# A change to a kernel

A Trainium2 kernel in raw Bass. Each change is traced through the code before it is run; then its result is given, and at the end why.

## The inputs

From the reference program:

~~~python
D_MODEL = 1024
BATCH = 1
SEQ = 1024
DEPTH = 2
GRID_W = 64
CTX_LEN = 256
EPS = 1e-6
NEG_INF = -1e30
HEAD_DIM = 64
N_Q_HEADS = (D_MODEL // 2) // HEAD_DIM
N_KV_HEADS = N_Q_HEADS // 4
Q_GROUP = N_Q_HEADS // N_KV_HEADS
WINDOW = 128
BLOCK = 128
ROPE_BASE = 10000.0
ATT_WIDTH = N_Q_HEADS * HEAD_DIM
KV_WIDTH = N_KV_HEADS * HEAD_DIM
GM_WIDTH = D_MODEL // 2
GM_GROUPS = 8
GM_GROUP_DIM = GM_WIDTH // GM_GROUPS
CHUNK = 128
Q_END = ATT_WIDTH
KV_END = Q_END + 2 * KV_WIDTH
IN_WIDTH = KV_END + 2 * GM_WIDTH
MIX_WIDTH = ATT_WIDTH + GM_WIDTH
POOL_SIZES = (2, 4, 8, 16)
POOL_GROUPS = len(POOL_SIZES)
POOL_GROUP_DIM = D_MODEL // POOL_GROUPS
D_FF_DENSE = 256 * ((8 * D_MODEL // 3 + 255) // 256)
N_EXPERTS = 8
TOP_K = 2
D_FF_EXPERT = 7 * D_MODEL // 2
N_EVEN = (DEPTH + 1) // 2
N_ODD = DEPTH // 2
kernel_name = "hybrid_window_gmlp_pool_moe_dit"
_drawn_inputs = setup_inputs
def setup_inputs(seed: int = 0) -> dict:
    key = jax.random.key(seed)
    ks = jax.random.split(key, 24)
    D = D_MODEL
    f32 = jnp.float32
    nrm = lambda k, shp, s: jax.random.normal(k, shp, f32) * s
    return {
        "x": nrm(ks[0], (BATCH, SEQ, D), 1.0),
        "c": nrm(ks[1], (BATCH, D), 1.0),
        "ctx": nrm(ks[2], (BATCH, CTX_LEN, D), 1.0),
        "c_ctx": nrm(ks[3], (D,), 1.0),
        "w_ada": nrm(ks[4], (DEPTH, D, 6 * D), D ** -0.5),
        "b_ada": nrm(ks[5], (DEPTH, 6 * D), 0.02),
        "w_in": nrm(ks[6], (N_EVEN, D, IN_WIDTH), D ** -0.5),
        "attn_sink": nrm(ks[7], (N_EVEN, N_Q_HEADS), 1.0),
        "gm_gain": 1.0 + nrm(ks[8], (N_EVEN, GM_WIDTH), 0.1),
        "gm_w_s": nrm(ks[9], (N_EVEN, GM_GROUPS, CHUNK, CHUNK), CHUNK ** -0.5),
        "gm_b_s": 1.0 + nrm(ks[10], (N_EVEN, GM_GROUPS, CHUNK), 0.1),
        "w_out": nrm(ks[11], (N_EVEN, MIX_WIDTH, D), MIX_WIDTH ** -0.5),
        "ffn_w_gate": nrm(ks[12], (N_EVEN, D, D_FF_DENSE), D ** -0.5),
        "ffn_w_up": nrm(ks[13], (N_EVEN, D, D_FF_DENSE), D ** -0.5),
        "ffn_w_down": nrm(ks[14], (N_EVEN, D_FF_DENSE, D), D_FF_DENSE ** -0.5),
        "pool_w": nrm(ks[15], (N_ODD, POOL_GROUPS, POOL_GROUP_DIM, POOL_GROUP_DIM), POOL_GROUP_DIM ** -0.5),
        "pool_scale": 1.0 + nrm(ks[16], (N_ODD, D), 0.1),
        "router_w": nrm(ks[17], (N_ODD, D, N_EXPERTS), D ** -0.5),
        "moe_w_gate": nrm(ks[18], (N_ODD, N_EXPERTS, D, D_FF_EXPERT), D ** -0.5),
        "moe_w_up": nrm(ks[19], (N_ODD, N_EXPERTS, D, D_FF_EXPERT), D ** -0.5),
        "moe_w_down": nrm(ks[20], (N_ODD, N_EXPERTS, D_FF_EXPERT, D), D_FF_EXPERT ** -0.5),
        "final_gain": 1.0 + nrm(ks[21], (D,), 0.1),
    }
def setup_inputs(seed=0):
    import zlib
    import numpy as np
    out = dict(_drawn_inputs(seed))
    spreads = {}
    factors = {'attn_sink': 31.127}
    for name, (base, spread) in spreads.items():
        noise = np.random.default_rng([zlib.crc32(name.encode()), seed]).standard_normal(out[name].shape)
        drawn = base * np.exp(spread * noise) if base else spread * noise
        out[name] = __import__('jax').numpy.asarray(drawn.astype(out[name].dtype))
    for name, factor in factors.items():
        out[name] = (out[name] * factor).astype(out[name].dtype)
    return out
~~~

## The kernel

This version passes the check below. Parts that the changes do not touch are left out, as marked.

~~~python
from contextlib import ExitStack
import numpy as np
import concourse.bass as bass
from concourse import mybir
P = 128
D = 1024
SEQ = 1024
CTX_LEN = 256
DEPTH = 2
GRID_W = 64
EPS = 1e-6
NEG_INF = -1e30
HEAD = 64
Q_HEADS = D // 2 // HEAD
# ... lines 15 to 26 left out
KD = D // P
TX = SEQ // P
TC = CTX_LEN // P
CHUNK_FF = 256
FB = CHUNK_FF // P
TOKENS = 512
TILES_PASS = TOKENS // P
# ... lines 34 to 39 left out
def constants():
# ... lines 41 to 52 left out
    for g, w in enumerate(POOL_SIZES):
        for i in range(SEQ):
            lo, hi = max(i - w // 2, 0), min(i + (w - 1 - w // 2), SEQ - 1) + 1
# ... lines 56 to 71 left out
    def sem(name):
        used.append(nc.alloc_semaphore(f"{phase}_{name}"))
        return used[-1]
    ctx.callback(clear)
    return sem
def modulation_phase(nc, mod, dram, keep):
    F, R = mybir.dt.float32, mybir.dt.float32r
    ACT, ALU = mybir.ActivationFunctionType, mybir.AluOpType
    ctx = ExitStack()
    with ctx:
        def sb(n, s, d=F):
            return ctx.enter_context(nc.sbuf_tensor(f"mod_{n}", s, d))
# ... lines 84 to 88 left out
        sem = phase_semaphores(nc, ctx, "mod")
# ... lines 90 to 106 left out
        small_ld, x_ld = sem("small_ld"), [sem(f"x_ld{i}") for i in range(3)]
# ... lines 108 to 111 left out
        turned, whole, rounded, split = sem("turned"), sem("whole"), sem("rounded"), sem("split")
# ... lines 113 to 173 left out
        def _(act):
# ... lines 175 to 184 left out
            for t in range(TX + TC):
                act.activation(x_sb[:, t, :], x_sb[:, t, :], ACT.Copy, scale=rstd[:, t:t + 1]).then_inc(normed, 1)
            act.wait_ge(col_out, CHUNKS)
            i = 0
            for first, tiles, col in GROUPS:
                w = tiles * P
                for k in range(KD):
                    act.wait_ge(turned, i + 1)
                    if i >= 2:
                        act.wait_ge(split, i - 1)
# ... lines 195 to 198 left out
                    act.activation(keep["x_hi"][:, k, first * P:first * P + w], x_full[:, i % 2, 0:w], ACT.Copy)\
                       .then_inc(rounded, 1)
                    i += 1
        @block.vector
        def _(dve):
# ... lines 204 to 231 left out
            for first, tiles, _ in GROUPS:
                for k in range(KD):
                    dve.wait_ge(rounded, i + 1)
                    here = slice(first * P, (first + tiles) * P)
                    dve.tensor_tensor(keep["x_lo"][:, k, here], x_full[:, i % 2, 0:tiles * P],
                                      keep["x_hi"][:, k, here].bitcast(F), ALU.subtract).then_inc(split, 1)
                    i += 1
def projection_phase(nc, w_in, dram, keep):
    F, R = mybir.dt.float32, mybir.dt.float32r
    ACT, ALU = mybir.ActivationFunctionType, mybir.AluOpType
    ctx = ExitStack()
    with ctx:
        def sb(n, s, d=F):
            return ctx.enter_context(nc.sbuf_tensor(f"proj_{n}", s, d))
# ... lines 246 to 250 left out
        sem = phase_semaphores(nc, ctx, "proj")
        W = 256
        raw = [sb(f"raw{i}", [P, KD, W]) for i in range(2)]
# ... lines 254 to 264 left out
        rounded, split, mm, turned, turned_out, ready, chain, squared = (
            sem(n) for n in ("rounded", "split", "mm", "turned", "turned_out", "ready", "chain", "squared"))
# ... lines 267 to 275 left out
        def _(sp):
            rows = w_in.rearrange("a (k p) f -> p (a k) f", p=P)
            for i, piece in enumerate(PIECES):
                if i >= 2:
                    sp.wait_ge(split, i - 1)
# ... lines 281 to 297 left out
        def _(pe):
# ... lines 299 to 308 left out
            for u, (i, t) in enumerate(UNITS):
                pe.wait_ge(split, i + 1)
# ... lines 311 to 324 left out
        def _(act):
            def round_piece(i):
# ... lines 327 to 329 left out
                act.activation(w_hi[i % 2][:, :, :], raw[i % 2][:, :, :], ACT.Copy).then_inc(rounded, 1)
            def copy_turned(u):
# ... lines 332 to 334 left out
                if piece[0] == "q":
                    to = keep["q_t"][:, 2 * int(piece[1]):2 * int(piece[1]) + 2, t * P:(t + 1) * P]
                    act.activation(to, turn_ps[i % 2][:, :, :], ACT.Copy, scale=float(HEAD) ** -0.5).then_inc(turned_out, 1)
                else:
                    act.activation(keep["k_t"][:, t * P:(t + 1) * P], turn_ps[i % 2][:, 0, :], ACT.Copy).then_inc(turned_out, 1)
# ... lines 340 to 359 left out
        def _(dve):
# ... lines 361 to 365 left out
            def rest(i):
                dve.wait_ge(rounded, i + 1)
                dve.tensor_tensor(w_lo[i % 2][:, :, :], raw[i % 2][:, :, :], w_hi[i % 2][:, :, :].bitcast(F), ALU.subtract)\
                   .then_inc(split, 1)
# ... lines 370 to 385 left out
            for u, (i, t) in enumerate(UNITS):
# ... lines 387 to 397 left out
                if PIECES[i] != "kv":
                    rotate(u, t, 4, to[:, :]).then_inc(ready, 1)
                    dve.wait_ge(ready, n + 1)
                    dve.sem_inc(left["dve"], 1)
# ... lines 402 to 410 left out
def attention_phase(nc, sink, w_ada, dram, keep):
    F = mybir.dt.float32
    ACT, ALU, AX = mybir.ActivationFunctionType, mybir.AluOpType, mybir.AxisListType
    ctx = ExitStack()
    with ctx:
        def sb(n, s, d=F):
            return ctx.enter_context(nc.sbuf_tensor(f"att_{n}", s, d))
# ... lines 418 to 422 left out
        sem = phase_semaphores(nc, ctx, "att")
# ... lines 424 to 453 left out
        def place(h):
            side = h // (Q_HEADS // 2)
# ... lines 456 to 481 left out
        def _(pe):
# ... lines 483 to 509 left out
            def value(g, quarter):
                n, h = STEPS[g * GROUP]
                first, last, _ = band(n)
                side = h // (Q_HEADS // 2)
                cols = slice(side * HEAD, (side + 1) * HEAD)
# ... lines 515 to 594 left out
        def _(act):
# ... lines 596 to 619 left out
            def copy_turned(s):
# ... lines 621 to 626 left out
                act.activation(prob_t[g % 2][:, 0:(last - first) // P, h, :],
                               near_t[:, 0:last - first].rearrange("p (a q) -> p a q", q=P), ACT.Copy).then_inc(near_copied, 1)
# ... lines 629 to 639 left out
def modulation_rest_phase(nc, b_ada, w_out, dram, keep):
    F = mybir.dt.float32
    ACT, ALU = mybir.ActivationFunctionType, mybir.AluOpType
    ctx = ExitStack()
    with ctx:
        def sb(n, s):
            return ctx.enter_context(nc.sbuf_tensor(f"rest_{n}", s, F))
        sem = phase_semaphores(nc, ctx, "rest")
# ... lines 648 to 657 left out
        KB = 2
        BLOCKS = KD // KB
        raw = [sb(f"raw{i}", [P, KB, D]) for i in range(2)]
        raw_ld, rounded, split = [sem(f"raw_ld{i}") for i in range(2)], sem("rounded"), sem("split")
        block = ctx.enter_context(nc.Block())
        @block.sync
        def _(sp):
# ... lines 665 to 672 left out
            for b in range(BLOCKS):
                if b >= 2:
                    sp.wait_ge(split, b - 1)
                sp.dma_start(raw[b % 2][:, :, :], blocks[:, b * KB:(b + 1) * KB, :]).then_inc(raw_ld[b % 2], 16)
# ... lines 677 to 695 left out
        def _(act):
            for b in range(BLOCKS):
                act.wait_ge(raw_ld[b % 2], 16 * (b // 2 + 1))
                act.activation(keep["w_out_hi"][:, b * KB:(b + 1) * KB, :], raw[b % 2][:, :, :], ACT.Copy).then_inc(rounded, 1)
        @block.vector
        def _(dve):
# ... lines 702 to 709 left out
            for b in range(BLOCKS):
                dve.wait_ge(rounded, b + 1)
                dve.tensor_tensor(keep["w_out_lo"][:, b * KB:(b + 1) * KB, :], raw[b % 2][:, :, :],
                                  keep["w_out_hi"][:, b * KB:(b + 1) * KB, :].bitcast(F), ALU.subtract).then_inc(split, 1)
            dve.wait_ge(col_mm, 1)
            for at, i in enumerate(columns):
                layer, vec = REST_VECTORS[i]
                cols = keep["ffn_cols"] if layer == 0 else keep["moe_cols"]
                slot, added = {3: (1, 0.0), 4: (0, 1.0), 5: (2, 0.0)}[vec]
                dve.scalar_tensor_tensor(cols[:, slot, :], col_ps[:, at, :], added, col_bias[:, at, :], ALU.add, ALU.add)
def mixer_output_phase(nc, gm, dram, keep):
    F, R = mybir.dt.float32, mybir.dt.float32r
    ACT, ALU = mybir.ActivationFunctionType, mybir.AluOpType
    ctx = ExitStack()
    with ctx:
        def sb(n, s, d=F):
            return ctx.enter_context(nc.sbuf_tensor(f"mix_{n}", s, d))
# ... lines 727 to 731 left out
        sem = phase_semaphores(nc, ctx, "mix")
# ... lines 733 to 751 left out
        ld, x_ld = sem("ld"), [sem(f"x_ld{i}") for i in range(2)]
# ... lines 753 to 765 left out
        def _(sp):
# ... lines 767 to 769 left out
            for t in range(TX):
                if t >= 2:
                    sp.wait_ge(x_ok, t - 1)
                sp.dma_start(x_in[t % 2][:, :], x_tiles[t]).then_inc(x_ld[t % 2], 16)
# ... lines 774 to 782 left out
        def _(pe):
# ... lines 784 to 803 left out
            def project(t):
# ... lines 805 to 807 left out
                for half in range(2):
                    bank = y_ps[2 * (t % 2) + half]
                    cols = slice(half * 512, (half + 1) * 512)
# ... lines 811 to 821 left out
        def _(act):
            for i in range(2):
                act.wait_ge(w_turned, i + 1)
                act.activation(w_s_t[:, 4 * i:4 * i + 4, :], turn_ps[i][:, :, :], ACT.Copy).then_inc(w_copied, 1)
# ... lines 826 to 835 left out
            def norm(t):
# ... lines 837 to 845 left out
                act.activation(x_norm[t % 2][:, :], x_new[t % 2][:, :], ACT.Copy, scale=srstd[:, t:t + 1]).then_inc(x_normed, 1)
# ... lines 847 to 852 left out
        def _(dve):
# ... lines 854 to 867 left out
            def gate(g):
                cols = slice(g * HEAD, (g + 1) * HEAD)
# ... lines 870 to 872 left out
            def rest_cat(t):
                for half in range(2):
                    dve.wait_ge(cat_rounded, 2 * t + half + 1)
                    dve.tensor_tensor(cat_lo[t % 2][:, 4 * half:4 * half + 4, :], by_feature(t, half),
                                      cat_hi[t % 2][:, 4 * half:4 * half + 4, :].bitcast(F), ALU.subtract).then_inc(cat_split, 1)
            def add(t):
                dve.wait_ge(y_mm, t + 1)
                if t:
                    dve.wait_ge(x_ok, t)
                for half in range(2):
                    x = dve.tensor_tensor(gated[:, half * 512:(half + 1) * 512], y_ps[2 * (t % 2) + half][:, :],
                                          keep["gate0"][:, half * 512:(half + 1) * 512], ALU.mult)
                x.then_inc(y_read, 1)
                dve.wait_ge(y_read, t + 1)
                dve.wait_ge(x_ld[t % 2], 16 * (t // 2 + 1))
                if t >= 2:
                    dve.wait_ge(x_st[t % 2], 32 * (t // 2))
                    dve.wait_ge(x_normed, t - 1)
                dve.tensor_tensor(x_new[t % 2][:, :], gated[:, :], x_in[t % 2][:, :], ALU.add).then_inc(x_ok, 1)
# ... lines 892 to 906 left out
def pool_phase(nc, pool_w, pool_scale, ident, dram):
    F = mybir.dt.float32
    ACT, ALU = mybir.ActivationFunctionType, mybir.AluOpType
    ctx = ExitStack()
    with ctx:
        def sb(n, s, d=F):
            return ctx.enter_context(nc.sbuf_tensor(f"pool_{n}", s, d))
# ... lines 914 to 918 left out
        sem = phase_semaphores(nc, ctx, "pool")
        G = len(POOL_SIZES)
        GD = D // G
# ... lines 922 to 971 left out
        def _(pe):
            def difference(t):
# ... lines 974 to 977 left out
                for g in range(G):
                    cols = slice(g * GD, (g + 1) * GD)
# ... lines 980 to 1016 left out
        def _(act):
# ... lines 1018 to 1037 left out
            def norm(t):
# ... lines 1039 to 1043 left out
                act.activation(x_norm[t % 2][:, :], x[:, t, :], ACT.Copy, scale=rstd[:, TX + t:TX + t + 1]).then_inc(normed, 1)
# ... lines 1045 to 1056 left out
        def _(dve):
# ... lines 1058 to 1079 left out
            for t in range(TX):
# ... lines 1081 to 1083 left out
                for half in range(2):
                    cols = slice(half * 512, (half + 1) * 512)
# ... lines 1086 to 1091 left out
def routing_phase(nc, router_w, dram, keep):
    F, I = mybir.dt.float32, mybir.dt.int32
    ACT, ALU, AX = mybir.ActivationFunctionType, mybir.AluOpType, mybir.AxisListType
    ctx = ExitStack()
    with ctx:
        def sb(n, s, d=F):
            return ctx.enter_context(nc.sbuf_tensor(f"route_{n}", s, d))
# ... lines 1099 to 1103 left out
        sem = phase_semaphores(nc, ctx, "route")
        E = N_EXPERTS
        router = sb("router", [P, KD, E])
        before = sb("before", [P, P])
        ones = sb("ones", [P, P])
        expert_of = sb("expert_of", [P, E])
# ... lines 1110 to 1118 left out
        either = sb("either", [P, TX, E])
# ... lines 1120 to 1142 left out
        x_ld = [sem(f"x_ld{g}") for g in range(2)]
# ... lines 1144 to 1149 left out
        def _(sp):
            for g in range(2):
                sp.dma_start(x[:, 4 * g:4 * g + 4, :], dram["xn"][g * TOKENS:(g + 1) * TOKENS, :].rearrange("(t p) d -> p t d", p=P))\
                  .then_inc(x_ld[g], 16)
            for to, name in ((before[:, :], "before"), (ones[:, :], "ones"), (keep["tokens"][:, :], "tokens")):
                sp.dma_start(to, dram[name]).then_inc(ld, 16)
            sp.dma_start(expert_of[:, :], dram["count_up"][0:E].partition_broadcast(P)).then_inc(ld, 16)
# ... lines 1157 to 1167 left out
        def _(pe):
# ... lines 1169 to 1176 left out
            for g in range(2):
                pe.wait_ge(x_ld[g], 16)
# ... lines 1179 to 1207 left out
        def _(dve):
# ... lines 1209 to 1233 left out
            dve.tensor_tensor(gap[:, :], best[:, :, 1], best[:, :, 0], ALU.subtract).then_inc(gap_ok, 1)
# ... lines 1235 to 1287 left out
def output_phase(nc, final_gain, dram, keep, out):
    F = mybir.dt.float32
    ACT, ALU = mybir.ActivationFunctionType, mybir.AluOpType
    ctx = ExitStack()
    with ctx:
        def sb(n, s, d=F):
            return ctx.enter_context(nc.sbuf_tensor(f"out_{n}", s, d))
        sem = phase_semaphores(nc, ctx, "out")
# ... lines 1296 to 1303 left out
        x_ld = [sem(f"x_ld{t}") for t in range(TX)]
# ... lines 1305 to 1308 left out
        def _(sp):
            sp.dma_start(gain[:, :], final_gain.partition_broadcast(P)).then_inc(ld, 16)
            for t in range(TX):
                sp.dma_start(x[:, t, :], dram["x3"][t * P:(t + 1) * P, :]).then_inc(x_ld[t], 16)
# ... lines 1313 to 1334 left out
        def _(dve):
            def add(t):
                dve.wait_ge(x_ld[t], 16)
                dve.wait_ge(y_ld[t], 16 * TOP_K)
                for i in range(TOP_K):
                    dve.scalar_tensor_tensor(x[:, t, :], y[:, t, i, :], keep["weight"][:, i, t:t + 1], x[:, t, :],
                                             ALU.mult, ALU.add).then_inc(chain if i == 0 else x_ok, 1)
                    if i == 0:
                        dve.wait_ge(chain, t + 1)
# ... lines 1344 to 1359 left out
def expert_mlp_phase(nc, name, shape, weights, columns, ident, rows_of, y_rows, table, prepare=None, gate_row=None):
    F, R = mybir.dt.float32, mybir.dt.float32r
    ACT, ALU, AX = mybir.ActivationFunctionType, mybir.AluOpType, mybir.AxisListType
    passes, C = shape
    gate_w, up_w, down_w = weights
    ctx = ExitStack()
    with ctx:
        def sb(n, s, d=F):
# ... lines 1368 to 1383 stand in the diff
        x_full = h_full
        h = [sb(f"h{i}", [P, FB, 2, TOKENS], R) for i in range(2)]
        y_t = sb("y_t", [P, KD, TOKENS])
        y_out = sb("y_out", [P, 2, D])
        g_ps = [ps(f"g{f}") for f in range(FB)]
# ... lines 1389 to 1395 stand in the diff
        x_turned, x_rounded, x_whole, x_split = (sem(n) for n in ("x_t", "x_rnd", "x_wh", "x_spl"))
        g_done, u_done, silu_done, h_whole, h_rounded, h_split = (sem(n) for n in ("g_mm", "u_mm", "silu", "h_wh", "h_rnd", "h_spl"))
        halves_added, y_whole = sem("halves"), sem("y_wh")
        y_done, y_added, y_turned, y_left, y_right = (sem(n) for n in ("y_mm", "y_add", "y_t2", "y_l", "y_r"))
        gate_loaded = sem("gate_ld") if table is not None else None
        gate_all = y_t[:, 0:2, :].rearrange("p a b -> p (a b)")
        def few(width):
            return table is not None and width == P
        W0, U0, X0, H0, Y0, A0, T0, O0 = 1, 2 * FB, KD, FB, 2 * KD, 4, KD, TILES_PASS
        block = ctx.enter_context(nc.Block())
        def each_pass(eng, body):
# ... lines 1407 to 1410 left out
            with eng.Fori(0, passes) as p:
# ... lines 1412 to 1458 left out
        def parity(p, c):
            return (c if table is not None else p * C + c) % 2
        def chunk_pairs(eng, p, first, last, body):
            pairs = (last - first + 1) // 2
            with eng.Fori(0, pairs) as i:
                body(2 * i + first, parity(p, first))
                body(2 * i + first + 1, parity(p, first + 1))
            for c in range(first + 2 * pairs, last + 1):
                body(c, parity(p, c))
        @block.sync
        def _(sp):
            def pick(w, expert, lo_row, rows, lo_col, cols):
# ... lines 1471 to 1512 stand in the diff
                    rows_of(pool, p, t, x_rows[:, t, :]).then_inc(x_loaded, 16)
# ... lines 1514 to 1521 stand in the diff
            each_pass(pool, one_pass)
        @block.tensor
        def _(pe):
            pe.sem_inc(u_done, U0)
            pe.sem_inc(y_done, Y0)
            def turn_rows(p, k):
                if k == 0:
                    pe.wait_ge(x_loaded, (p + 1) * TILES_PASS * 16)
# ... lines 1530 to 1545 left out
            def hidden(p, c, par, width, narrow):
# ... lines 1547 to 1549 left out
                for f in range(FB):
                    for bank, w_hi, w_lo, split, freed, done in (
                            (g_ps[f], g_hi[par], g_lo[par], g_split, silu_done, g_done),
                            (u_ps[f], u_hi[par], u_lo[par], u_split, h_whole, u_done)):
                        if f == 0:
                            pe.wait_ge(split, n + W0 + 1)
# ... lines 1556 to 1560 left out
            def down(p, c, par, width, narrow, ready_next=False):
# ... lines 1562 to 1567 left out
                pe.wait_ge(d_split, n + W0 + 1)
                pe.wait_ge(h_split, (n + 1) * FB + H0)
                for db in range(KD):
                    if ready_next and db < KD - 4:
                        turn_rows(p + 1, db + 4)
                    pe.wait_ge(y_added, n * KD + db - 3 + A0)
                    for f in range(FB):
                        wh, wl = (w[:, f, db * P:(db + 1) * P] for w in (d_hi[par], d_lo[par]))
                        last = product(y_ps[db % 4], wh, wl, h[par][:, f, :, :], width, narrow, f == 0, f == FB - 1)
                    last.then_inc(y_done, 1)
# ... lines 1578 to 1591 left out
            def hidden_few(p, c, par, first, count):
                n = p * C + c
                early = type(c) is int and c < 2
                if first == 0:
                    if early and c == 0:
                        pe.wait_ge(x_split, (p + 1) * KD + 2)
                    pe.wait_ge(g_split, n + W0 + 1)
                    pe.wait_ge(u_split, n + W0 + 1)
# ... lines 1600 to 1607 left out
                if first + count == KD:
                    last.then_inc(u_done, FB)
# ... lines 1610 to 1617 left out
            def down_few(p, c, par):
# ... lines 1619 to 1623 left out
                pe.wait_ge(d_split, n + W0 + 1)
# ... lines 1625 to 1628 left out
                for half in range(2):
                    cols = slice(half * 512, (half + 1) * 512)
                    for f in range(FB):
# ... lines 1632 to 1634 left out
                        pe.matmul(y_ps[half][:, :], hh, d_hi[par][:, f, cols], start=first and f == 0, stop=False)
                        pe.matmul(y_ps[half][:, :], hh, d_lo[par][:, f, cols], start=False, stop=False)
                        last = pe.matmul(y_ps[half][:, :], hl, d_hi[par][:, f, cols], start=False, stop=final and f == FB - 1)
                last.then_inc(y_done, KD)
            def pass_of_few(p):
                def step(c, par):
                    hidden_few(p, c, par, 0, KD // 2)
                    turn_few(p, c - 1, 1 - par)
                    hidden_few(p, c, par, KD // 2, KD // 2)
                    down_few(p, c - 1, 1 - par)
                hidden_few(p, 0, parity(p, 0), 0, KD)
                step(1, parity(p, 1))
                chunk_pairs(pe, p, 2, C - 1, step)
                turn_few(p, C - 1, parity(p, C - 1))
                down_few(p, C - 1, parity(p, C - 1))
                pe.sem_inc(y_turned, KD)
            def one_pass(p, width, narrow):
# ... lines 1652 to 1654 left out
                hidden(p, 0, parity(p, 0), width, narrow)
                def step(c, par):
                    hidden(p, c, par, width, narrow)
                    down(p, c - 1, 1 - par, width, narrow)
                chunk_pairs(pe, p, 1, C - 1, step)
                down(p, C - 1, parity(p, C - 1), width, narrow, has_next(p))
                turn_result(p, width)
            for k in range(KD):
                turn_rows(0, k)
            each_width(pe, "pe", one_pass)
        @block.scalar
        def _(act):
            act.sem_inc(silu_done, H0)
            act.sem_inc(y_left, O0)
            for i in range(2):
# ... lines 1670 to 1677 stand in the diff
            def round_u(p, c, par):
                n = p * C + c
                round_up(n, par, raw_u, u_hi, u_loaded, u_rounded, u_done, (n - 1) * FB + U0)
            def round_d(p, c, par):
                n = p * C + c
                round_up(n, par, raw_d, d_hi, d_loaded, d_rounded, y_done, (n - 1) * KD + Y0)
            def silu(p, c, f, width, narrow):
# ... lines 1685 to 1693 left out
            def round_hidden(p, c, par, f, width):
                n = p * C + c
                act.wait_ge(h_whole, n * FB + f + 1 + H0)
                act.wait_ge(y_done, (n - 1) * KD + Y0)
                act.activation(h[par][:, f, 0, 0:width], h_full[:, f, 0:width], ACT.Copy).then_inc(h_rounded, 1)
            def ready_tokens(p):
                act.wait_ge(u_done, p * C * FB + U0)
                act.wait_ge(h_split, p * C * FB + H0)
                for k in range(KD):
# ... lines 1703 to 1707 left out
                    act.activation(x[:, k, 0, :], x_full[:, k % 2, :], ACT.Copy).then_inc(x_rounded, 1)
            def silu_few(p, c, par):
                act.wait_ge(u_done, (p * C + c + 1) * FB + U0)
                act.activation(h_full[:, par, 0:CHUNK_FF], g_ps[par][:, 0:CHUNK_FF], ACT.Silu).then_inc(silu_done, FB)
            def round_few(p, c, par):
                n = p * C + c
                act.wait_ge(g_done, (n + 1) * FB)
                act.wait_ge(y_done, (n - 1) * KD + Y0)
                act.activation(h[par][:, :, 0, 0:P], u_ps[par][:, 0:CHUNK_FF].rearrange("p (f q) -> p f q", f=FB), ACT.Copy)\
                   .then_inc(h_rounded, FB)
# ... lines 1718 to 1731 stand in the diff
                act.dma_start(y_rows(p, 0), y_out[:, 0, :]).then_inc(y_stored[0], 16)
                for t in range(1, TILES_PASS):
                    act.wait_ge(y_stored[t % 2], (p * (TILES_PASS // 2) + t // 2 + 1) * 16)
                    act.sem_inc(y_stored[t % 2], 16)
            def one_pass(p, width, narrow):
                if few(width):
                    pass_of_few(p)
                    return
                if table is not None:
                    act.sem_inc(gate_loaded, 16)
                def step(c, par, round_next=True):
                    if round_next:
                        round_g(p, c + 1, 1 - par)
                    silu(p, c, 0, width, narrow)
                    if round_next:
                        round_u(p, c + 1, 1 - par)
                    round_hidden(p, c, par, 0, width)
                    silu(p, c, 1, width, narrow)
                    round_hidden(p, c, par, 1, width)
                    round_d(p, c, par)
                chunk_pairs(act, p, 0, C - 2, step)
                step(C - 1, parity(p, C - 1), has_next(p))
# ... lines 1754 to 1756 left out
                for t in range(TILES_PASS):
                    if t < tiles:
                        act.wait_ge(y_turned, p * KD + 2 * t + 1 + T0)
                        act.wait_ge(y_stored[t % 2], (p * (TILES_PASS // 2) + t // 2 + 1) * 16)
                        act.activation(y_out[:, t % 2, 0:D // 2], y_ps[2 * t % 4][:, :], ACT.Copy)\
# ... lines 1762 to 1765 left out
                    else:
                        act.wait_ge(y_stored[t % 2], (p * (TILES_PASS // 2) + t // 2 + 1) * 16)
                        act.sem_inc(y_stored[t % 2], 16)
            if table is None:
                ready_tokens(0)
            round_g(0, 0, 0)
# ... lines 1772 to 1778 left out
            act.sem_inc(all_stored, 1)
        @block.vector
        def _(dve):
            if table is not None:
                dve.memset(y_t[:, :, :], 0.0).then_inc(y_added, A0)
                dve.wait_ge(y_added, A0)
            else:
# ... lines 1786 to 1791 stand in the diff
            dve.sem_inc(y_right, O0)
# ... lines 1793 to 1803 stand in the diff
                n = p * C + c
                dve.wait_ge(g_done, n * FB + f + 1)
                dve.wait_ge(h_split, n * FB + f - FB + 1 + H0)
                add_halves(h_full[:, f, 0:width], g_ps[f], width)
            def add_up(p, c, f, width):
                dve.wait_ge(u_done, (p * C + c) * FB + f + 1 + U0)
                add_halves(h_full[:, f, TOKENS // 2:TOKENS // 2 + width], u_ps[f], width)
            def whole(p, c, f, width, narrow):
# ... lines 1812 to 1817 left out
                dve.wait_ge(u_done, n * FB + f + 1 + U0)
                dve.tensor_tensor(h_full[:, f, 0:width], h_full[:, f, 0:width], up, ALU.mult)\
                   .then_inc(h_whole, 1)
            def rest_hidden(p, c, par, f, width):
                n = p * C + c
                dve.wait_ge(h_rounded, n * FB + f + 1)
                dve.tensor_tensor(h[par][:, f, 1, 0:width], h_full[:, f, 0:width], h[par][:, f, 0, 0:width].bitcast(F),
                                  ALU.subtract).then_inc(h_split, 1)
            def add(p, c, db, cols, first=False):
                n = p * C + c
                dve.wait_ge(y_done, n * KD + db + 1 + Y0)
                gate = columns[:, 2, db:db + 1]
                if first:
                    dve.tensor_scalar(y_t[:, db, 0:cols], y_ps[db % 4][:, 0:cols], gate, None, ALU.mult)\
                       .then_inc(y_added, 1)
                else:
                    dve.wait_ge(y_added, (n - 1) * KD + db + 1 + A0)
                    dve.scalar_tensor_tensor(y_t[:, db, 0:cols], y_ps[db % 4][:, 0:cols], gate,
                                             y_t[:, db, 0:cols], ALU.mult, ALU.add).then_inc(y_added, 1)
            def split_tokens(p, k):
                dve.wait_ge(x_rounded, p * KD + k + 1)
                dve.tensor_tensor(x[:, k, 1, :], x_full[:, k % 2, :], x[:, k, 0, :].bitcast(F),
                                  ALU.subtract).then_inc(x_split, 1)
            def whole_few(p, c, par):
                n = p * C + c
                dve.wait_ge(silu_done, (n + 1) * FB + H0)
                gated = h_full[:, par, 0:CHUNK_FF]
                dve.tensor_tensor(gated, gated, g_ps[par][:, CHUNK_FF:2 * CHUNK_FF], ALU.mult).then_inc(h_whole, FB)
            def rest_few(p, c, par):
                dve.wait_ge(h_rounded, (p * C + c + 1) * FB)
                dve.tensor_tensor(h[par][:, :, 1, 0:P], u_ps[par][:, 0:CHUNK_FF].rearrange("p (f q) -> p f q", f=FB),
                                  h[par][:, :, 0, 0:P].bitcast(F), ALU.subtract).then_inc(h_split, FB)
            def pass_of_few(p):
                dve.sem_inc(halves_added, 2 * C * FB)
                def step(c, par):
# ... lines 1853 to 1858 stand in the diff
                    split_tokens(p + 1, k)
                dve.wait_ge(y_done, (p + 1) * C * KD + Y0)
                dve.wait_ge(gate_loaded, (p + 1) * 16)
                dve.wait_ge(y_stored[0], (p * (TILES_PASS // 2) + 1) * 16)
                for half in range(2):
                    cols = slice(half * 512, (half + 1) * 512)
                    last = dve.tensor_tensor(y_out[:, 0, cols], y_ps[half][:, :], gate_all[:, cols], ALU.mult)
                last.then_inc(y_right, TILES_PASS)
                dve.sem_inc(y_added, C * KD)
                dve.sem_inc(y_whole, 1)
            def one_pass(p, width, narrow):
# ... lines 1870 to 1872 left out
                cols = 2 * width if narrow else width
                if not narrow and table is not None:
                    dve.sem_inc(halves_added, 2 * C * FB)
                def step(c, par, share=2, rest_next=True):
                    if narrow:
                        add_gate(p, c, 0, width)
                    if rest_next:
                        rest_g(p, c + 1, 1 - par)
                    if narrow:
                        add_up(p, c, 0, width)
                    whole(p, c, 0, width, narrow)
                    if narrow:
                        add_gate(p, c, 1, width)
                        rest_hidden(p, c, par, 0, width)
                    if rest_next:
                        rest_u(p, c + 1, 1 - par)
                    if narrow:
                        add_up(p, c, 1, width)
                    else:
                        rest_hidden(p, c, par, 0, width)
                    whole(p, c, 1, width, narrow)
                    if share == 1:
                        dve.wait_ge(y_turned, p * KD + T0)
                    if share:
                        for db in range(2):
# ... lines 1898 to 1904 stand in the diff
                chunk_pairs(dve, p, 2, C - 2, step)
                step(C - 1, parity(p, C - 1), 2, has_next(p))
                if has_next(p):
                    split_tokens(p + 1, 0)
                    split_tokens(p + 1, 1)
                for db in range(KD):
                    if has_next(p) and db + 2 < KD:
                        split_tokens(p + 1, db + 2)
                    add(p, C - 1, db, cols)
                if narrow:
                    dve.wait_ge(y_added, (p + 1) * C * KD + A0)
                    dve.tensor_tensor(y_t[:, :, 0:width], y_t[:, :, 0:width], y_t[:, :, width:cols], ALU.add)\
                       .then_inc(y_whole, 1)
                else:
                    dve.wait_ge(y_added, (p + 1) * C * KD + A0)
                    dve.sem_inc(y_whole, 1)
# ... lines 1921 to 1935 left out
def backbone(nc, a, tables, out):
    F, R, I = mybir.dt.float32, mybir.dt.float32r, mybir.dt.int32
# ... lines 1938 to 1942 left out
    with outer:
        outer.enter_context(nc.allow_non_contiguous_dma(reason="small vectors and tables, one number to a partition"))
        def sb(stack, n, s, d=F):
            return stack.enter_context(nc.sbuf_tensor(n, s, d))
# ... lines 1947 to 1962 left out
        with left:
# ... lines 1964 to 1966 left out
            with right:
                with tokens_side:
                    for name in ("x_hi", "x_lo"):
                        keep[name] = tokens_side.enter_context(nc.sbuf_tensor(name, [P, KD, SEQ + CTX_LEN], R))
# ... lines 1971 to 2001 left out
        def slot_tile(pool, p, t, to):
            pool.tensor_copy(keep["token_now"][:, t:t + 1], keep["token_of"][:, bass.ds(p * TILES_PASS + t, 1)]).then_inc(picked, 1)
            pool.wait_ge(picked, p * TILES_PASS + t + 1)
            pool.sem_inc(gathered, 1)
# ... lines 2006 to 2029 left out
~~~

## The check

Each version is built for the chip and then run in the instruction-level simulator with its race detector on. The run must end, and the outputs must be finite and agree with the reference within bounds. A version can fail by a data race, a semaphore race, a deadlock, NaN or inf, wrong values, a read of memory that it has not written, or a refusal by the build. The simulator fills memory that was never written with NaN and refuses most reads of bytes that still belong to an earlier tile. The race detector takes semaphore waits and drains, with what follows from them, as order. Queue order serves between TensorE's matmuls and transposes, except in the row-tile case below; on another engine it does not order a compute instruction's write after an earlier compute instruction's read, whatever the distance. It also counts as data races, when nothing orders them, two engines on one PSUM bank and 32-partition quadrant, reads included; two matmuls from different row tiles of one tiling mode into one bank and quadrant; and two Pool instructions in which different Q7 cores both read or both write the same 16 partitions, the cores being counted from each operand's start partition. A wait on an engine's compute instruction covers its earlier compute instructions. Most reads of SBUF or PSUM bytes last written under another tensor's name are refused, padding included.

## Change 1, to the kernel above

~~~diff
--- before.py
+++ after.py
@@ -1368,16 +1368,17 @@
             return ctx.enter_context(nc.sbuf_tensor(f"{name}_{n}", s, d))
         def ps(n):
             return ctx.enter_context(nc.psum_tensor(f"{name}_{n}", [P, TOKENS], F))
+        def in_place(n, s):
+            raw = nc.alloc_sbuf_tensor_at(f"{name}_raw_{n}", s, F, offset=nc.sbuf_base)
+            return sb(n, s, R), raw
         sem = phase_semaphores(nc, ctx, name)
-        raw_g = sb("raw_g", [P, KD, CHUNK_FF])
-        raw_u = sb("raw_u", [P, KD, CHUNK_FF])
-        raw_d = sb("raw_d", [P, FB, D])
         gu_hi = [sb(f"gu_hi{i}", [P, KD, 2, CHUNK_FF], R) for i in range(2)]
-        gu_lo = [sb(f"gu_lo{i}", [P, KD, 2, CHUNK_FF], R) for i in range(2)]
+        gu_lo, raw_gu = zip(*(in_place(f"gu_lo{i}", [P, KD, 2, CHUNK_FF]) for i in range(2)))
         g_hi, u_hi = ([w[:, :, side, :] for w in gu_hi] for side in range(2))
         g_lo, u_lo = ([w[:, :, side, :] for w in gu_lo] for side in range(2))
+        raw_g, raw_u = ([w[:, :, side, :] for w in raw_gu] for side in range(2))
         d_hi = [sb(f"d_hi{i}", [P, FB, D], R) for i in range(2)]
-        d_lo = [sb(f"d_lo{i}", [P, FB, D], R) for i in range(2)]
+        d_lo, raw_d = zip(*(in_place(f"d_lo{i}", [P, FB, D]) for i in range(2)))
         x_rows = sb("x_rows", [P, TILES_PASS, D])
         x = sb("x", [P, KD, 2, TOKENS], R)
         h_full = sb("h_full", [P, FB, TOKENS])
@@ -1389,7 +1390,8 @@
         u_ps = [ps(f"u{f}") for f in range(FB)]
         y_ps = [ps(f"y{i}") for i in range(4)]
         x_ps = [g_ps[0], u_ps[0], g_ps[1], u_ps[1]]
-        g_loaded, u_loaded, d_loaded, x_loaded, all_stored = (sem(n) for n in ("g_ld", "u_ld", "d_ld", "x_ld", "all_st"))
+        g_loaded, u_loaded, d_loaded = ([sem(f"{n}_ld{i}") for i in range(2)] for n in "gud")
+        x_loaded, all_stored = (sem(n) for n in ("x_ld", "all_st"))
         y_stored = [sem(f"y_st{i}") for i in range(2)]
         g_rounded, u_rounded, d_rounded = (sem(n) for n in ("g_rnd", "u_rnd", "d_rnd"))
         g_split, u_split, d_split = (sem(n) for n in ("g_spl", "u_spl", "d_spl"))
@@ -1471,42 +1473,37 @@
                 if table is None:
                     return w[0, bass.ds(lo_row, rows), bass.ds(lo_col, cols)]
                 return w[bass.ds(expert, 1), bass.ds(lo_row, rows), bass.ds(lo_col, cols)].rearrange("a r c -> (a r) c")
-            def load_in(p, c, expert):
+            def load_in(p, c, par, expert):
                 n = p * C + c
-                sp.wait_ge(g_split, n + W0)
-                sp.dma_start(raw_g[:, :, :], pick(gate_w, expert, 0, D, c * CHUNK_FF, CHUNK_FF)
-                             .rearrange("(k p) f -> p k f", p=P)).then_inc(g_loaded, 16)
-                sp.wait_ge(u_split, n + W0)
-                sp.dma_start(raw_u[:, :, :], pick(up_w, expert, 0, D, c * CHUNK_FF, CHUNK_FF)
-                             .rearrange("(k p) f -> p k f", p=P)).then_inc(u_loaded, 16)
-            def load_down(p, c, expert):
-                sp.wait_ge(d_split, p * C + c + W0)
-                sp.dma_start(raw_d[:, :, :], pick(down_w, expert, c * CHUNK_FF, CHUNK_FF, 0, D)
-                             .rearrange("(b p) d -> p b d", p=P)).then_inc(d_loaded, 16)
+                sp.wait_ge(u_done, (n - 1) * FB + U0)
+                sp.dma_start(raw_g[par][:, :, :], pick(gate_w, expert, 0, D, c * CHUNK_FF, CHUNK_FF)
+                             .rearrange("(k p) f -> p k f", p=P)).then_inc(g_loaded[par], 16)
+                sp.dma_start(raw_u[par][:, :, :], pick(up_w, expert, 0, D, c * CHUNK_FF, CHUNK_FF)
+                             .rearrange("(k p) f -> p k f", p=P)).then_inc(u_loaded[par], 16)
+            def load_down(p, c, par, expert):
+                sp.wait_ge(y_done, (p * C + c - 1) * KD + Y0)
+                sp.dma_start(raw_d[par][:, :, :], pick(down_w, expert, c * CHUNK_FF, CHUNK_FF, 0, D)
+                             .rearrange("(b p) d -> p b d", p=P)).then_inc(d_loaded[par], 16)
             def expert_of(p):
                 if table is None:
                     return 0
                 return sp.value_load(table[0:1, 0, bass.ds(p, 1)], min_val=0, max_val=gate_w.shape[0] - 1)
             def one_pass(p):
                 expert = expert_of(p)
-                with sp.Fori(1, C) as c:
-                    load_in(p, c, expert)
-                    load_down(p, c - 1, expert)
+                def step(c, par):
+                    load_in(p, c, par, expert)
+                    load_down(p, c - 1, 1 - par, expert)
+                chunk_pairs(sp, p, 1, C - 1, step)
                 if has_next(p):
-                    load_in(p + 1, 0, expert_of(p + 1))
-                load_down(p, C - 1, expert)
+                    load_in(p + 1, 0, parity(p + 1, 0), expert_of(p + 1))
+                load_down(p, C - 1, parity(p, C - 1), expert)
             if table is None:
                 sp.wait_ge(x_loaded, TILES_PASS * 16)
-            load_in(0, 0, expert_of(0))
+            load_in(0, 0, 0, expert_of(0))
             each_pass(sp, one_pass)
         @block.gpsimd
         def _(pool):
             pool.sem_inc(x_turned, X0)
-            def rest_d(p, c, par):
-                n = p * C + c
-                pool.wait_ge(d_rounded, n + 1)
-                pool.tensor_tensor(d_lo[par][:, :, :], raw_d[:, :, :], d_hi[par][:, :, :].bitcast(F), ALU.subtract)\
-                    .then_inc(d_split, 1)
             def fetch(p):
                 pool.wait_ge(x_turned, p * KD + X0)
                 for t in range(TILES_PASS):
@@ -1514,8 +1511,6 @@
             def one_pass(p):
                 if has_next(p):
                     fetch(p + 1)
-                chunk_pairs(pool, p, 0, C - 1, lambda c, par: rest_d(p, c, par))
-            pool.sem_inc(d_split, W0)
             if prepare:
                 prepare(pool)
             fetch(0)
@@ -1670,8 +1665,8 @@
                 act.sem_inc(y_stored[i], 16)
             def round_up(n, par, raw, hi, loaded, rounded, freed, count):
                 act.wait_ge(freed, count)
-                act.wait_ge(loaded, (n + 1) * 16)
-                act.activation(hi[par][:, :, :], raw[:, :, :], ACT.Copy).then_inc(rounded, 1)
+                act.wait_ge(loaded[par], (n - par) * 8 + 16)
+                act.activation(hi[par][:, :, :], raw[par][:, :, :], ACT.Copy).then_inc(rounded, 1)
             def round_g(p, c, par):
                 n = p * C + c
                 round_up(n, par, raw_g, g_hi, g_loaded, g_rounded, u_done, (n - 1) * FB + U0)
@@ -1718,14 +1713,16 @@
             def pass_of_few(p):
                 act.wait_ge(y_turned, p * KD + T0)
                 act.dma_start(gate_all, gate_row.partition_broadcast(P)).then_inc(gate_loaded, 16)
-                def step(c, par):
-                    round_g(p, c + 1, 1 - par)
+                def step(c, par, round_next=True):
                     silu_few(p, c, par)
                     round_u(p, c + 1, 1 - par)
+                    round_d(p, c, par)
                     round_few(p, c, par)
-                    round_d(p, c, par)
+                    if round_next:
+                        round_g(p, c + 2, par)
+                round_g(p, 1, parity(p, 1))
                 chunk_pairs(act, p, 0, C - 2, step)
-                step(C - 1, parity(p, C - 1))
+                step(C - 1, parity(p, C - 1), False)
                 ready_tokens(p + 1)
                 act.wait_ge(y_right, (p + 1) * TILES_PASS + O0)
                 act.sem_inc(y_left, TILES_PASS)
@@ -1786,6 +1783,7 @@
                 dve.sem_inc(y_added, A0)
             dve.sem_inc(g_split, W0)
             dve.sem_inc(u_split, W0)
+            dve.sem_inc(d_split, W0)
             dve.sem_inc(h_whole, H0)
             dve.sem_inc(h_split, H0)
             dve.sem_inc(x_split, 2)
@@ -1793,11 +1791,13 @@
             dve.sem_inc(y_turned, T0)
             def rest(n, par, raw, hi, lo, rounded, split):
                 dve.wait_ge(rounded, n + 1)
-                dve.tensor_tensor(lo[par][:, :, :], raw[:, :, :], hi[par][:, :, :].bitcast(F), ALU.subtract).then_inc(split, 1)
+                dve.tensor_tensor(lo[par][:, :, :], raw[par][:, :, :], hi[par][:, :, :].bitcast(F), ALU.subtract).then_inc(split, 1)
             def rest_g(p, c, par):
                 rest(p * C + c, par, raw_g, g_hi, g_lo, g_rounded, g_split)
             def rest_u(p, c, par):
                 rest(p * C + c, par, raw_u, u_hi, u_lo, u_rounded, u_split)
+            def rest_d(p, c, par):
+                rest(p * C + c, par, raw_d, d_hi, d_lo, d_rounded, d_split)
             def add_halves(to, bank, width):
                 dve.reduce_sum(to, bank[:, 0:2 * width].rearrange("p (s w) -> p w s", s=2), AX.X).then_inc(halves_added, 1)
             def add_gate(p, c, f, width):
@@ -1853,6 +1853,7 @@
                     rest_g(p, c + 1, 1 - par)
                     whole_few(p, c, par)
                     rest_u(p, c + 1, 1 - par)
+                    rest_d(p, c, par)
                     rest_few(p, c, par)
                 chunk_pairs(dve, p, 0, C - 1, step)
                 for k in range(KD):
@@ -1898,7 +1899,11 @@
                             add(p, c - 1, db, cols, share == 1)
                     rest_hidden(p, c, par, 1, width)
                     if share:
-                        for db in range(2, KD):
+                        for db in range(2, 5):
+                            add(p, c - 1, db, cols, share == 1)
+                    rest_d(p, c, par)
+                    if share:
+                        for db in range(5, KD):
                             add(p, c - 1, db, cols, share == 1)
                 step(0, parity(p, 0), 0)
                 step(1, parity(p, 1), 1)
~~~

### Trace

1. Hunks in order.
 - Allocation: `raw_g`, `raw_u` and `raw_d` become two buffers each. They lie over `gu_lo{i}` and `d_lo{i}` through `alloc_sbuf_tensor_at(..., offset=nc.sbuf_base)`.
 - Semaphores: `g_loaded`, `u_loaded` and `d_loaded` become pairs.
 - SP: loads take `par`, wait on `u_done` or `y_done` instead of the splits, and run through `chunk_pairs`.
 - Pool: `rest_d`, its loop and the initial `d_split` increment leave.
 - ACT: `round_up` uses `loaded[par]` and `raw[par]`; `pass_of_few` is reordered, with `round_g` one chunk further ahead.
 - DVE: initial `d_split`, a new `rest_d`, placed in the few step and in the ordinary step between adds 4 and 5.

2. Addresses and space. `raw` is placed at `nc.sbuf_base`, then `sb(n, s, R)` takes the next slot of the same shape and element size. Could alignment separate them? `gu_lo0` follows `gu_hi1`, 8\*2\*256\*4 = 16384 bytes per partition; `d_lo0` follows `d_hi1`, 2\*1024\*4 = 8192 bytes. Both sizes keep any start alignment, so the base after them is already aligned and the two names coincide. The placement call's inner behaviour is not printed. Space falls by 3\*8 KiB. `raw_g` and `g_lo` slice their parents with the same `side`, so elements correspond byte for byte.

3. Ownership under the names. DMA writes `raw_g[par]`; ACT reads it under the raw name in `round_up`; DVE reads it and writes `lo[par]` in one elementwise instruction; PE reads the lo name. The next DMA writes the raw name before anyone reads it. The gate and up sides are disjoint, so splitting one leaves the other's name intact. Can ACT read raw after DVE has overwritten it? `dve.wait_ge(rounded, n + 1)` follows the completed ACT read. The operands are SBUF, both inputs start at partition 0, and PE still gets an fp32r tensor written by an fp32r output. Closed.

4. Can a gate or up load overwrite a lo buffer still in use? The load of n waits `u_done >= (n - 1) * FB + U0`, with FB = 2 and U0 = 4.
 - n=0: 2, met by `pe.sem_inc(u_done, U0)`.
 - n=1: 4, the same.
 - n=2: 6, chunk 0 finished.
 - n=7: 16, six chunks, 0 to 5; chunk 5 used the same parity.
 In `hidden` the up bank is last within each f; PE matmuls complete in program order, as the Trainium skill's TensorE page states, so both sides are read by then. `hidden_few` increments by FB on its last product. PE had waited on both splits, so the ACT and DVE reads of raw are also behind `u_done`.

5. The down load waits `y_done >= (n - 1) * KD + Y0`, Y0 = 16. n=0: 8; n=2: 24, chunk 0's eight done; n=7: 64, chunks 0 to 5 done. Each `down` waits `d_split, n + W0 + 1` first, and `down_few` reads `d_lo` before the instruction with `then_inc(y_done, KD)`. This closes both the PE reads and the earlier vector split.

6. Load counts. ACT waits `(n - par) * 8 + 16`: n=0: 16 on semaphore 0; n=1: 16 on semaphore 1; n=2: 32; n=13: 112, the seventh odd load. Does par equal n's parity? Dense C = 11 and parity uses p\*C+c, so pass 1 starts at n=11 with par 1, matching `parity(p + 1, 0)`. Expert C = 14 is even, so c's parity suffices. Could two DMAs share a semaphore in flight? The Trainium skill's DMA page warns of exactly that. Load n+2 waits for chunk n's products, which needed load n fully landed. The hazard does not arise.

7. SP loops. Dense `chunk_pairs(sp, p, 1, C - 1, step)` gives five pairs, 1 to 10. Expert gives six pairs, 1 to 12, then 13. Each step loads down c-1 with `1 - par`; the tail loads down C-1. Nothing is skipped or repeated, and columns end at 14\*256 = 3584. The tail's integer offsets have the same form as `load_in(0, 0, ...)`.

8. Ordinary pass: does a cycle appear? SP issues in(c), down(c-1), in(c+1), down(c). in(c+1) needs hidden c-1; down(c) needs down products c-2. ACT step c ends in `round_d(c)`, needing the same products and the load. DVE reaches `rest_d(c)` after `rest_hidden(c,1)`; ACT's `round_hidden` is already behind it. Does it need add 5 of chunk c-1? No: adds for c-2 were all in DVE step c-1, and products c-2 do not need later adds. PE may still be inside down(c-1) while DVE waits for `d_rounded`, but ACT does not depend on its products. At c=0 and share 0, `rest_d(0)` still runs. At C-1 it precedes the final adds.

9. Few pass. `round_g(p,1)` comes first, then steps give 2 to 14 for c=0 to 12; the last step gives none. That is 14 roundings, 1 to C, as before. `round_g(c+2)` waits `u_done` for hidden c, already reached by `silu_few(c)`; its load needs hidden c and, before it in SP, down products c-2. At c=0 DVE needs g_rounded(1), supplied before `silu_few(0)`. Middle c=6: ACT does silu 6, round_u 7, round_d 6, and then waits turn 6; PE needs g_split 7 and u_split 7 before that turn. `round_g(7)` was made in step 5, and DVE runs `rest_g(7)`, `whole_few(6)`, `rest_u(7)`, `rest_d(6)` in ACT's supply order. At c=13, `round_u(C)` uses the next pass's first load, issued before down C-1, needing hidden C-2. No cycle shows.

10. What goes with the Pool loop? Its only wait was `d_rounded`. `fetch(p+1)` keeps `x_turned >= (p+1)*KD + X0`, hence completed gathers and turns of pass p; `x_rows` and `token_now` are protected by that. For `d_split`, all increments now come from DVE: 1, then one per chunk, and PE waits n+2. There is one incrementing engine and no earlier false meeting.

11. Semaphore number grows by three, in a phase that releases its own. `d_lo` and `raw_d` are indexable tuples, so every use `[par][:, :, :]` remains valid.

12. Weighing: the riskiest new access is DMA n into bytes whose lo copy PE read for n-2. `sp.wait_ge(u_done, (n - 1) * FB + U0)` and its `y_done` twin close it. The remaining doubt is the unseen placement call and the few-path lines left out. The forecast is a pass.

Verdict before the run: it passes the check (chance of passing: 85 in 100).

### Result

The version passed the check. It also gave the right result on a Trainium2 chip.

## Why change 1 passed

A near version failed with a semaphore race:

~~~text
SemaphoreRace: Activation (I-8179) waits for semaphore $104 ffn_g_ld >= 16, which can be met by SP (I-6723) (incremented it to 16) and also by SP (I-6743) (incremented it to 32): on hardware the wait may pass after either.
~~~

From that version to this one:

~~~diff
--- before.py
+++ after.py
@@ -1391,5 +1391,6 @@
         y_ps = [ps(f"y{i}") for i in range(4)]
         x_ps = [g_ps[0], u_ps[0], g_ps[1], u_ps[1]]
-        g_loaded, u_loaded, d_loaded, x_loaded, all_stored = (sem(n) for n in ("g_ld", "u_ld", "d_ld", "x_ld", "all_st"))
+        g_loaded, u_loaded, d_loaded = ([sem(f"{n}_ld{i}") for i in range(2)] for n in "gud")
+        x_loaded, all_stored = (sem(n) for n in ("x_ld", "all_st"))
         y_stored = [sem(f"y_st{i}") for i in range(2)]
         g_rounded, u_rounded, d_rounded = (sem(n) for n in ("g_rnd", "u_rnd", "d_rnd"))
@@ -1477,11 +1478,11 @@
                 sp.wait_ge(u_done, (n - 1) * FB + U0)
                 sp.dma_start(raw_g[par][:, :, :], pick(gate_w, expert, 0, D, c * CHUNK_FF, CHUNK_FF)
-                             .rearrange("(k p) f -> p k f", p=P)).then_inc(g_loaded, 16)
+                             .rearrange("(k p) f -> p k f", p=P)).then_inc(g_loaded[par], 16)
                 sp.dma_start(raw_u[par][:, :, :], pick(up_w, expert, 0, D, c * CHUNK_FF, CHUNK_FF)
-                             .rearrange("(k p) f -> p k f", p=P)).then_inc(u_loaded, 16)
+                             .rearrange("(k p) f -> p k f", p=P)).then_inc(u_loaded[par], 16)
             def load_down(p, c, par, expert):
                 sp.wait_ge(y_done, (p * C + c - 1) * KD + Y0)
                 sp.dma_start(raw_d[par][:, :, :], pick(down_w, expert, c * CHUNK_FF, CHUNK_FF, 0, D)
-                             .rearrange("(b p) d -> p b d", p=P)).then_inc(d_loaded, 16)
+                             .rearrange("(b p) d -> p b d", p=P)).then_inc(d_loaded[par], 16)
             def expert_of(p):
                 if table is None:
@@ -1665,5 +1666,5 @@
             def round_up(n, par, raw, hi, loaded, rounded, freed, count):
                 act.wait_ge(freed, count)
-                act.wait_ge(loaded, (n + 1) * 16)
+                act.wait_ge(loaded[par], (n - par) * 8 + 16)
                 act.activation(hi[par][:, :, :], raw[par][:, :, :], ACT.Copy).then_inc(rounded, 1)
             def round_g(p, c, par):
~~~

With two raw buffers, the loads of chunks 0 and 1 can be in flight together. They wait for `u_done` at 2 and 4, and `pe.sem_inc(u_done, U0)` gives 4 at the start. Under the near version's shared `g_loaded`, ACT's wait for 16 could therefore be met by either DMA's increments. That is the message: `ffn_g_ld >= 16`, met by SP (I-6723) and by SP (I-6743). The two are likely the loads of chunks 0 and 1, since the message gives no chunk.

The rule comes from the message and from the Trainium skill's DMA page: engines finish independently, so where a wait counts only some of the DMAs in flight together, the others need another semaphore. Here `.then_inc(g_loaded[par], 16)` and `act.wait_ge(loaded[par], (n - par) * 8 + 16)` supply that. Load n+2, the next on the same semaphore, waits for chunk n's products; PE began those after the split, the rounding and the landing of load n.

The same `u_done` wait, with its `y_done` twin for the down weights, keeps a DMA off `gu_lo` and `d_lo` bytes that PE still reads. In the kernel before the change, the single raw buffer protected the shared semaphore: `sp.wait_ge(g_split, n + W0)` held load n until load n-1 had been consumed.

The trace in hindsight. The forecast was right. Step 6 decided it: it asks whether two DMAs in flight share a semaphore and closes that through chunk n's products. Its counts recompute: 16 and 16 for n=0 and 1, 32 for n=2, 112 for n=13. Steps 4 and 5 close the overwriting of the lo buffers with correct counts (6 and 16, 24 and 64).

Step 2 rested on the unprinted behaviour of `alloc_sbuf_tensor_at`; the result settles that the build accepts the placement and that the values come out right. Steps 4, 9 and 10 leaned in part on left-out lines, among them parts of `hidden`, the few path's turn and `slot_tile`. The simulator pass shows no race or deadlock there, and the chip run gave the right result.

To carry over. When a load buffer is doubled, check whether two of its DMAs can now be in flight on one completion semaphore, and, where a wait counts the earlier DMA alone, whether the next DMA on that semaphore is issued only after the earlier one has landed.
